# A change to a kernel

A Trainium2 kernel in Tile for eight cores. Each change is traced through the code before it is run; then its result is given, and at the end why.

## The inputs

From the reference program:

~~~python
D_MODEL = 2048
BATCH = 1
SEQ = 512
DEPTH = 1
HEAD_DIM = 128
SB_HEADS = 6
SB_WIDTH = SB_HEADS * HEAD_DIM
SC_GROUPS = 4
SC_WIDTH = SC_GROUPS * HEAD_DIM
GDN_HEADS = 6
GDN_WIDTH = GDN_HEADS * HEAD_DIM
D_MIX = SB_WIDTH + SC_WIDTH + GDN_WIDTH
SC_CONV = 3
GDN_CONV = 4
GDN_CHUNK = 64
SB_BLOCK = 128
D_FF = 4 * D_MODEL
RMS_EPS = 1e-6
L2_EPS = 1e-6
IN_DIM = 3 * SB_WIDTH + 3 * SC_WIDTH + 3 * GDN_WIDTH + GDN_WIDTH + 2 * GDN_HEADS
kernel_name = "hybrid_sb_conv_gdn_block"
_drawn_inputs = setup_float32
def setup_float32(seed: int = 0) -> dict:
    key = jax.random.key(0)
    ks = jax.random.split(key, 14)
    f32 = jnp.float32
    x = jax.random.normal(ks[0], (BATCH, SEQ, D_MODEL), f32)
    norm1_w = 1.0 + 0.02 * jax.random.normal(ks[1], (DEPTH, D_MODEL), f32)
    w_in = jax.random.normal(ks[2], (DEPTH, D_MODEL, IN_DIM), f32) * D_MODEL ** -0.5
    sc_conv_w = jax.random.normal(ks[3], (DEPTH, SC_CONV, SC_WIDTH), f32) * SC_CONV ** -0.5
    gdn_conv_w = jax.random.normal(ks[4], (DEPTH, GDN_CONV, 3 * GDN_WIDTH), f32) * GDN_CONV ** -0.5
    gdn_a_log = jnp.log(jax.random.uniform(ks[5], (DEPTH, GDN_HEADS), f32, 1.0, 16.0))
    dt = jnp.exp(jax.random.uniform(ks[6], (DEPTH, GDN_HEADS), f32, np.log(1e-3), np.log(1e-1)))
    gdn_dt_bias = dt + jnp.log(-jnp.expm1(-dt))
    gdn_norm_w = 1.0 + 0.02 * jax.random.normal(ks[7], (DEPTH, HEAD_DIM), f32)
    w_out = jax.random.normal(ks[8], (DEPTH, D_MIX, D_MODEL), f32) * D_MIX ** -0.5
    norm2_w = 1.0 + 0.02 * jax.random.normal(ks[9], (DEPTH, D_MODEL), f32)
    w_up = jax.random.normal(ks[10], (DEPTH, D_MODEL, D_FF), f32) * D_MODEL ** -0.5
    w_down = jax.random.normal(ks[11], (DEPTH, D_FF, D_MODEL), f32) * D_FF ** -0.5
    final_norm_w = 1.0 + 0.02 * jax.random.normal(ks[12], (D_MODEL,), f32)
    return {"x": x, "norm1_w": norm1_w, "w_in": w_in, "sc_conv_w": sc_conv_w,
            "gdn_conv_w": gdn_conv_w, "gdn_a_log": gdn_a_log, "gdn_dt_bias": gdn_dt_bias,
            "gdn_norm_w": gdn_norm_w, "w_out": w_out, "norm2_w": norm2_w, "w_up": w_up,
            "w_down": w_down, "final_norm_w": final_norm_w}
def setup_float32(seed=0):
    import zlib
    import numpy as np
    out = dict(_drawn_inputs(seed))
    spreads = {}
    factors = {'norm1_w': 2.745,
     'gdn_a_log': 3.216,
     'gdn_norm_w': 30.075,
     'norm2_w': 11.215,
     'final_norm_w': 8.488}
    for name, (base, spread) in spreads.items():
        noise = np.random.default_rng([zlib.crc32(name.encode()), seed]).standard_normal(out[name].shape)
        drawn = base * np.exp(spread * noise) if base else spread * noise
        out[name] = __import__('jax').numpy.asarray(drawn.astype(out[name].dtype))
    for name, factor in factors.items():
        out[name] = (out[name] * factor).astype(out[name].dtype)
    return out
def setup_inputs():
    return {k: jnp.asarray(v).astype(jnp.bfloat16) for k, v in setup_float32(0).items()}
~~~

## The kernel

This version passes the check below. Parts that the changes do not touch are left out, as marked.

~~~python
import contextlib
import numpy as np
import ml_dtypes
from concourse import mybir
import concourse.bass as bass
BF = mybir.dt.bfloat16
F32 = mybir.dt.float32
U16 = mybir.dt.uint16
ALU = mybir.AluOpType
ACT = mybir.ActivationFunctionType
GROUPS = [list(range(8))]
def input_shard_spec():
# ... lines 13 to 18 left out
def _consts():
# ... lines 20 to 22 left out
    mats["ident"] = (r == c)
    mats["triu"] = (r <= c)
    mats["sgt"] = (r > c)
    for s in (1, 2, 4, 8, 16, 32, 64):
        m = ((r // s) % 2 == 0) & (c // s == r // s + 1)
        mats["lv%d" % s] = m | (r == c)
# ... lines 29 to 35 left out
def kernel(tc, ins, outs):
    E = mybir.EngineType
    with (
        tc.sbuf_pool(name="sb", bufs=1) as sb,
        tc.psum_pool(name="ps", bufs=8) as pp,
# ... lines 41 to 45 left out
def _mixer(tc, ins, outs, sb, pp, order):
# ... lines 47 to 56 left out
    def psum(name, dt=F32):
        n = 512 if dt == F32 else 1024
        return pp.tile([128, n], dt, name=name, tag="ps")
    def bcast(dst, srct, **kw):
        with tc.collective(replica_groups=GROUPS, shared_outs=[dst], sems=1) as cc:
            inc = cc.remote_dma_broadcast_einops(dst, srct, remote_sem=cc.sems[0], **kw)
            cc.wait_inc(cc.sems[0], inc, acquire=[dst])
# ... lines 64 to 68 left out
    C = {n: cm[:, k, :] for k, n in enumerate(names)}
    ident = C["ident"]
# ... lines 71 to 73 left out
    for j in range(4):
        if j % 2 == 0:
            xt_ = sb.tile([128, 2, 4, 512], BF, name="x%d" % j, tag="A%d" % (j // 2))
        xp.append(xt_[:, j % 2])
# ... lines 78 to 90 left out
    for t in (1, 0, 2, 4, 3, 5):
        if t in (1, 2, 3):
            wpair = sb.tile([128, 2, 16, 128], BF, name="wp%d" % t, tag="wp%d" % (t - 1))
# ... lines 94 to 96 left out
    def load_w(dst, off, j, n=4):
        nc.sync.dma_start(out=dst[:, n * j:n * j + n, 0:128], in_=w_in[0, 128 * n * j:128 * n * (j + 1), bass.ds(off, 128)].rearrange("(k p) c -> p k c", p=128))
# ... lines 99 to 120 left out
    wout = sb.tile([128, 16, 256], BF, name="wout", tag="wout")
    nc.sync.dma_start(out=wout[:], in_=ins["w_out"][0].rearrange("(k p) c -> p k c", p=128))
# ... lines 123 to 130 left out
    NR = 12 + 6 + 1 + 2
# ... lines 132 to 136 left out
    nc.gpsimd.dma_start(out=abp[:, 0:1], in_=ins["gdn_a_log"][0:1, bass.ds(hh, 1)].to_broadcast((128, 1)))
    nc.gpsimd.dma_start(out=abp[:, 1:2], in_=ins["gdn_dt_bias"][0:1, bass.ds(hh, 1)].to_broadcast((128, 1)))
# ... lines 139 to 142 left out
    def const_tile(shape, v, name, dt=F32, eng=nc.vector):
        t = sb.tile(shape, dt, name=name)
        eng.memset(t[:], v)
# ... lines 146 to 149 left out
    ones = const_tile([128, 128], 1.0, "ones", BF)
# ... lines 151 to 161 left out
    nc.vector.tensor_copy(pm[:], predi[:].to_broadcast((128, 256)))
    ut = {}
    for t in range(3):
        ut[t] = sb.tile([128, 515], BF, name="u%d" % t)
        nc.vector.memset(ut[t][:, 0:3], 0.0)
    warm = psum("warm")
    for _ in range(9):
        nc.tensor.matmul(warm[:], ones[:], wz[:], start=True, stop=True)
    p1p = psum("p1p", BF)
    nc.tensor.transpose(p1p[:, 0:16], prow1[:], ident[0:16, 0:16])
# ... lines 172 to 176 left out
    def stats(j, blocks):
        for tb in blocks:
            jq = sb.tile([128, 512], BF, name="jq", tag="f%d" % tb)
            if tb < 3:
                nc.scalar.activation(jq[:], xp[j][:, tb, :], ACT.Square, accum_out=st[:, tb, j:j + 1])
            else:
                nc.vector.scalar_tensor_tensor(jq[:], xp[j][:, tb, :], 1.0, xp[j][:, tb, :], ALU.mult, ALU.mult, accum_out=st[:, tb, j:j + 1])
    def xpose(j):
        stats(j, (0, 1))
        for g in range(2):
            xtp = psum("xtp", BF)
            for kk in range(2):
                for tb in range(4):
                    nc.tensor.transpose(xtp[:, kk * 512 + tb * 128:kk * 512 + tb * 128 + 128], xp[j][:, tb, (2 * g + kk) * 128:(2 * g + kk + 1) * 128], ident)
            for kk in range(2):
                k = 4 * j + 2 * g + kk
                if k % 4 < 3:
                    nc.vector.tensor_scalar(hT(k), xtp[:, kk * 512:(kk + 1) * 512], pc1[:, k:k + 1], None, ALU.mult)
                else:
                    nc.scalar.activation(hT(k), xtp[:, kk * 512:(kk + 1) * 512], ACT.Copy, scale=pc1[:, k:k + 1])
# ... lines 197 to 200 left out
    def key(j):
        if j == 0:
            kps.append(psum("kps"))
        for k in range(4 * j, 4 * j + 4):
            nc.tensor.matmul(kps[0][:], wt[1][:, k, :], hT(k), start=(k == 0), stop=(k == 15))
    def tok(j):
        if j == 0:
            tps.extend(psum("tps%d" % tb) for tb in range(4))
# ... lines 209 to 220 left out
    pcolp = psum("pcolp", BF)
    nc.tensor.transpose(pcolp[:, 0:NR], prow[:], ident[0:NR, 0:NR])
    rsum = sb.tile([128, 4], F32, name="rsum")
    nc.vector.tensor_reduce(rsum[:], st[:], mybir.AxisListType.X, ALU.add)
    r1 = sb.tile([128, 4], F32, name="r1")
    nc.scalar.activation(r1[:], rsum[:], ACT.Ln, bias=e6[:], scale=1.0 / 2048)
    nc.scalar.activation(r1[:], r1[:], ACT.Exp, scale=-0.5)
    nea = sb.tile([128, 1], F32, name="nea")
    nc.scalar.activation(nea[:], abp[:, 0:1], ACT.Exp)
    dtb = sb.tile([128, 1], F32, name="dtb")
    nc.vector.tensor_copy(dtb[:], abp[:, 1:2])
    nc.vector.tensor_scalar(nea[:], nea[:], -1.0, None, ALU.mult)
    rhl = sb.tile([128, 2, 4], BF, name="rhl")
    nc.vector.tensor_copy(rhl[:, 0, :], r1[:])
    nc.vector.tensor_tensor(rhl[:, 1, :], r1[:], rhl[:, 0, :], ALU.subtract)
    rdg = []
    for u in range(2):
        rd = sb.tile([128, 4, 128], BF, name="rdg%d" % u, tag="h%d" % u)
        nc.vector.tensor_tensor(rd[:], ident.unsqueeze(1).to_broadcast((128, 4, 128)), rhl[:, u, :].unsqueeze(2).to_broadcast((128, 4, 128)), ALU.mult)
        rdg.append(rd)
    pcol = sb.tile([128, NR], F32, name="pcol")
    nc.vector.tensor_copy(pcol[:], pcolp[:, 0:NR])
    tok(2)
    key(3)
    rbp = psum("rbp")
    for u in range(2):
        nc.tensor.matmul(rbp[:], ones[:], rdg[u][:].rearrange("p a b -> p (a b)"), start=(u == 0), stop=(u == 1))
    rbc = sb.tile([128, 512], F32, name="rbc")
    nc.scalar.copy(rbc[:], rbp[:])
# ... lines 250 to 259 stand in the diff
        nc.vector.tensor_scalar(ab[:, :, tb], tps[tb][:, 128:130], r1[:, tb:tb + 1], None, ALU.mult)
    g1 = sb.tile([128, 4], F32, name="g1")
    nc.vector.tensor_scalar(g1[:], ab[:, 0, :], dtb[:, 0:1], 30.0, ALU.add, ALU.min)
    nc.scalar.activation(g1[:], g1[:], ACT.Exp)
    nc.scalar.activation(g1[:], g1[:], ACT.Ln, bias=one[:])
    gg = sb.tile([128, 4], F32, name="gg")
    nc.vector.scalar_tensor_tensor(gg[:], ab[:, 0, :], dtb[:, 0:1], g1[:], ALU.add, ALU.max)
    nc.vector.tensor_scalar(gg[:], gg[:], nea[:, 0:1], None, ALU.mult)
    ghl = sb.tile([128, 2, 4], BF, name="ghl")
    nc.vector.tensor_copy(ghl[:, 0, :], gg[:])
    nc.vector.tensor_tensor(ghl[:, 1, :], gg[:], ghl[:, 0, :], ALU.subtract)
    G = []
    for u in range(2):
        gt = sb.tile([128, 4, 128], BF, name="G%d" % u, tag="h%d" % u)
        nc.vector.tensor_tensor(
            gt[:], C["triu"].unsqueeze(1).to_broadcast((128, 4, 128)),
            ghl[:, u, :].unsqueeze(2).to_broadcast((128, 4, 128)), ALU.mult)
        G.append(gt)
    beta = sb.tile([128, 4], F32, name="beta")
    nc.scalar.activation(beta[:], ab[:, 1, :], ACT.Exp, scale=-1.0)
    sv = sb.tile([128, 4, 128], BF, name="sv")
    for tb in range(4):
        nc.scalar.activation(sv[:, tb, :], tps[tb][:, 0:128], ACT.Copy, scale=r1[:, tb:tb + 1])
    work = []
    def fill(n):
        for _ in range(min(n, len(work))):
            work.pop(0)()
    def queue_proj(t, done, h=None):
        box = []
        sl = slice(0, 512) if h is None else slice(h * 256, (h + 1) * 256)
        n = sl.stop - sl.start
        def mm(k):
            if k == 0:
                box.append(psum("proj%d" % t))
            nc.tensor.matmul(box[0][:, 0:n], wt[t][:, k, :], hT(k)[:, sl], start=(k == 0), stop=(k == 15))
            if k == 15:
# ... lines 296 to 323 stand in the diff
    def evac_z(ps, sl):
        h = sl.start // 256
        nc.vector.tensor_tensor(zraw[:, sl], ps[:, 0:256], rbc[:, sl], ALU.mult)
        e = sb.tile([128, 256], F32, name="ez%d" % h, tag="acc")
# ... lines 328 to 344 stand in the diff
    silu(cp, kT[:], "k")
    nc.vector.tensor_scalar(beta[:], beta[:], 1e30, 1.0, ALU.min, ALU.add)
    nc.vector.reciprocal(beta[:], beta[:])
    fill(9)
    dN = psum("dN")
    for c in range(4):
        for u in range(2):
            nc.tensor.matmul(dN[:, c * 128:(c + 1) * 128], G[u][:, c, :], C["sgt"], start=(u == 0), stop=(u == 1))
    Ds = sb.tile([128, 4, 128], BF, name="Ds", tag="h2")
    nc.scalar.activation(Ds[:].rearrange("p a b -> p (a b)"), dN[:], ACT.Exp)
    nc.vector.tensor_tensor(Ds[:], Ds[:], C["sgt"].unsqueeze(1).to_broadcast((128, 4, 128)), ALU.mult)
    dT = psum("dT")
    for u in range(2):
        nc.tensor.matmul(dT[:], C["sgt"], G[u][:].rearrange("p a b -> p (a b)"), start=(u == 0), stop=(u == 1))
    smp = psum("smp")
    for n, m in enumerate((C["triu"], C["sgt"], ones[:])):
        for u in range(2):
            nc.tensor.matmul(smp[:, 4 * n:4 * n + 4], m, ghl[:, u, :], start=(u == 0), stop=(u == 1))
    eg = sb.tile([128, 12], F32, name="eg")
    nc.scalar.activation(eg[:], smp[:, 0:12], ACT.Exp)
    fill(3)
    ksq = sb.tile([128, 512], BF, name="ksq", tag="ksq")
    nc.scalar.activation(ksq[:], kT[:], ACT.Square)
    kkp = psum("kkp")
    for c in range(4):
        nc.tensor.matmul(kkp[:, c * 128:(c + 1) * 128], kT[:, c * 128:(c + 1) * 128], kT[:, c * 128:(c + 1) * 128], start=True, stop=True)
    ssp = psum("ssp")
    for c in range(4):
        nc.tensor.matmul(ssp[:, c:c + 1], ksq[:, c * 128:(c + 1) * 128], ones[:, 0:1], start=True, stop=True)
    ssk = sb.tile([128, 4], F32, name="ssk")
    nc.vector.tensor_scalar(ssk[:], ssp[:, 0:4], 1e-6, None, ALU.add)
    nrk2 = sb.tile([128, 4], F32, name="nrk2")
    nc.vector.reciprocal(nrk2[:], ssk[:])
    nc.vector.scalar_tensor_tensor(nrk2[:], nrk2[:], -1.0, beta[:], ALU.mult, ALU.mult)
# ... lines 379 to 385 stand in the diff
    bcp = psum("bcp")
    for u in range(2):
        nc.tensor.matmul(bcp[:], ones[:], G[u][:].rearrange("p a b -> p (a b)"), start=(u == 0), stop=(u == 1))
    ebc = sb.tile([128, 512], BF, name="ebc")
    nc.scalar.activation(ebc[:], bcp[:], ACT.Exp)
    ktp = psum("ktp", BF)
    for c in range(4):
        nc.tensor.transpose(ktp[:, c * 128:(c + 1) * 128], kT[:, c * 128:(c + 1) * 128], ident)
    kbs = sb.tile([128, 4], F32, name="kbs")
    nkb = sb.tile([128, 4, 128], BF, name="nkb")
# ... lines 396 to 497 stand in the diff
        h, kbs_ = BANKS[bi]
        z = psum("z%d" % bi)
        zt.append(z)
        n = 0
        for i, kb in enumerate(kbs_):
            q0 = max(kb * 128, h * 256)
            w = (h + 1) * 256 - q0
            nc.tensor.matmul(z[:, n:n + w], sk_[:, kb * 128:(kb + 1) * 128], sq_[:, q0:q0 + w], start=(i == 0), stop=False, skip_group_check=True)
            if kb * 128 == q0:
                nc.tensor.matmul(z[:, n:n + 128], ident, C["mneg"], start=False, stop=False, skip_group_check=True)
            n += w
        t30 = sb.tile([128, 512], F32, name="t30_%d" % bi, tag=("e0", "e1", "acc")[bi])
        nc.vector.tensor_scalar(t30[:, 0:n], z[:, 0:n], 30.0, None, ALU.min)
        nc.scalar.activation(t30[:, 0:n], t30[:, 0:n], ACT.Exp)
        nc.scalar.activation(t30[:, 0:n], t30[:, 0:n], ACT.Ln, bias=one[:])
        sp_ = sb.tile([128, 512], BF, name="spt%d" % bi, tag="f%d" % bi)
        nc.vector.tensor_tensor(sp_[:, 0:n], z[:, 0:n], t30[:, 0:n], ALU.max)
        spt.append(sp_)
    def region(h, kb):
        bi = 0 if h == 0 else 1 + kb // 2
        q0 = max(kb * 128, h * 256)
        off = 0 if kb % 2 == 0 else 256
        return bi, off, q0, (h + 1) * 256 - q0
    def sb_sums(h):
        nk = 2 * h + 2
        for kb in range(nk):
            bi, off, q0, w = region(h, kb)
            for jb in range(kb, nk):
                bj, offj, qj, wj = region(h, jb)
                d = off + qj - q0
                nc.tensor.matmul(zt[bi][:, d:d + wj], C["ntri"] if jb == kb else nones[:], spt[bj][:, offj:offj + wj], start=False, stop=(jb == nk - 1), skip_group_check=True)
        for bi, (hb, kbs_) in enumerate(BANKS):
            if hb == h:
                n = 512 if kbs_ == (0, 1) and h == 1 else 384
                w_ = sb.tile([128, 512], BF, name="wT%d" % bi, tag="h%d" % bi)
                nc.scalar.activation(w_[:, 0:n], zt[bi][:, 0:n], ACT.Exp)
                wT.append(w_)
    ysend = [sb.tile([128, 2, 256], BF, name="ysend%d" % h) for h in range(2)]
    def sb_out(h):
        hsl = slice(h * 256, (h + 1) * 256)
        yp = psum("yp%d" % h)
        nk = 2 * h + 2
        for kb in range(nk):
            bi, off, q0, w = region(h, kb)
# ... lines 542 to 547 stand in the diff
        S = st_["S"]
        vnp = psum("vnp")
        st_["vnp"] = vnp
        nc.tensor.matmul(vnp[:, 0:128], TT[pr][:, cc_, :], vb[:, c, :], start=True, stop=(c == 0))
        if c > 0:
            nc.tensor.matmul(vnp[:, 0:128], nWT[:, c, :], S[:], start=False, stop=True)
        vn = sb.tile([128, 128], BF, name="vn%d" % c, tag="vn", bufs=2)
        nc.vector.tensor_copy(vn[:], vnp[:, 0:128])
        st_["vn"] = vn
    def scan_b(c):
        pr, cc_ = c // 2, c % 2
        S, vn, vnp = st_["S"], st_["vn"], st_["vnp"]
        if c < 3:
            nc.tensor.matmul(vnp[:, 128:256], kdc[:, c, :], vn[:], start=True, stop=True)
            Sn = sb.tile([128, 128], BF, name="S%d" % c, tag="S", bufs=2)
            if c == 0:
                nc.vector.tensor_copy(Sn[:], vnp[:, 128:256])
            else:
                nc.vector.scalar_tensor_tensor(Sn[:], S[:], eg[:, 8 + c:9 + c], vnp[:, 128:256], ALU.mult, ALU.add)
        if cc_ == 0:
            st_["op"] = psum("op")
        osl = st_["op"][:, cc_ * 128:(cc_ + 1) * 128]
        nc.tensor.matmul(osl, vn[:], AT[:, c, :], start=True, stop=(c == 0))
        if c > 0:
            nc.tensor.matmul(osl, S[:], qd[:, c * 128:(c + 1) * 128], start=False, stop=True)
        if c < 3:
            st_["S"] = Sn
    ozs = {}
    def norm_a(pr):
        hsl = slice(pr * 256, (pr + 1) * 256)
        op = st_["op"]
        osq = sb.tile([128, 256], BF, name="osq%d" % pr)
        nc.scalar.activation(osq[:], op[:, 0:256], ACT.Square)
        oz = sb.tile([128, 256], F32, name="oz%d" % pr, tag="oz%d" % pr)
        nc.vector.tensor_tensor(oz[:], op[:, 0:256], zg[:, hsl], ALU.mult)
        ozs[pr] = oz, osq
    def norm_b(pr):
        hsl = slice(pr * 256, (pr + 1) * 256)
        oz, osq = ozs[pr]
        mp = psum("mp")
        nc.tensor.matmul(mp[:, 0:256], c13[:], qsq[:, hsl], start=True, stop=False)
        nc.tensor.matmul(mp[:, 0:256], meanm[:], osq[:], start=False, stop=True)
        rr = sb.tile([128, 256], F32, name="rr%d" % pr, tag="rr%d" % pr)
        nc.scalar.activation(rr[:], mp[:, 0:256], ACT.Ln, bias=e10[:])
        nc.scalar.activation(rr[:], rr[:], ACT.Exp, scale=-0.5)
        nc.vector.tensor_tensor(oz[:], oz[:], sgz[pr][:], ALU.mult)
        nc.vector.tensor_tensor(ysend[pr][:, 0, :], oz[:], rr[:], ALU.mult)
        nc.vector.copy_predicated(ysend[pr][:, 0, :], pm[:], ysc[1][:, hsl])
    yT = []
    def send_y(h):
# ... lines 598 to 612 stand in the diff
        if part != 1:
            ops[h, m] = psum("op%d%d" % (h, m))
        ps = ops[h, m]
        for r in range(8) if part is None else range(4 * part, 4 * part + 4):
            for jj in range(2):
                kb = r if jj == 1 else (10 + r if r < 6 else r + 2)
                nc.tensor.matmul(ps[:, 0:256], wout[:, kb, msl], yT[h][:, r, jj, :], start=(r == 0 and jj == 0), stop=False)
        if part == 0:
            return
        for b in range(2):
            nc.tensor.matmul(ps[:, b * 128:(b + 1) * 128], xo[:, 2 * h + b, msl], ident, start=False, stop=(b == 1))
        if m == 0:
            xs1 = sb.tile([128, 2, 256], BF, name="xs1_%d" % h)
            xr = sb.tile([128, 2, 256], BF, name="xr1_%d" % h, tag=("f0", "f1")[h])
            ops[h] = xs1, xr
# ... lines 628 to 664 stand in the diff
        x1T = []
        x1o = sb.tile([128, 4, 256], BF, name="x1o", tag="e0")
        def send_x(h):
            xf = sb.tile([128, 8, 2, 256], BF, name="x1T%d" % h, tag="A%d" % (2 + h))
            bcast(xf[:], ops[h][0][:], repeat="R p j t -> S p R j t")
            x1T.append(xf)
        def x_own(h):
            xtp1 = psum("xtp1", BF)
            for b in range(2):
                for m in range(2):
                    nc.tensor.transpose(xtp1[:, b * 256 + m * 128:b * 256 + (m + 1) * 128], ops[h][1][:, m, b * 128:(b + 1) * 128], ident)
            nc.vector.tensor_copy(x1o[:, 2 * h:2 * h + 2, :].rearrange("p a b -> p (a b)"), xtp1[:, 0:512])
        send_x(0)
        send_y(1)
        x_own(0)
        x1f = sb.tile([128, 4, 256], BF, name="x1f", tag="e1")
        fwp = psum("fwp")
        nc.tensor.matmul(fwp[:, 0:256], C["sel8"][0:8, :], fw8[:], start=True, stop=True)
        fw = sb.tile([128, 256], F32, name="fw")
        nc.scalar.copy(fw[:], fwp[:, 0:256])
        blk8f = sb.tile([128, 128], F32, name="blk8f")
        nc.vector.tensor_copy(blk8f[:], C["blk8"])
        act = [sb.tile([128, 8, 256], BF, name="act%d" % h) for h in range(2)]
        r2 = sb.tile([128, 4], F32, name="r2")
        s2 = sb.tile([128, 4], F32, name="s2")
        for h in range(2):
            for f in range(8):
# ... lines 692 to 697 stand in the diff
                    bcast(x1f[:], x1o[:], rearrange="R (S a) t e -> S (a R) t e")
                ps = psum("up")
                for k in range(16):
                    nc.tensor.matmul(ps[:, 0:256], wup[:, k, f * 128:(f + 1) * 128], x1T[h][:, k // 2, k % 2, :], start=(k == 0), stop=(k == 15))
                rl = sb.tile([128, 256], F32, name="rl", tag=("oz0", "oz1", "rr0")[f % 3])
                nc.scalar.activation(rl[:], ps[:, 0:256], ACT.Relu)
                nc.vector.tensor_tensor(act[h][:, f, :], rl[:], rl[:], ALU.mult)
                if h == 1 and f == 2:
                    for b in range(4):
                        jk = sb.tile([128, 256], BF, name="jk", tag="jk", bufs=2)
                        nc.scalar.activation(jk[:], x1f[:, b, :], ACT.Square, accum_out=s2[:, b:b + 1])
                if h == 1 and f == 4:
                    s2p = psum("s2p")
                    nc.tensor.matmul(s2p[:, 0:4], blk8f[:], s2[:], start=True, stop=True)
                    nc.vector.tensor_scalar(r2[:], s2p[:, 0:4], 1.0 / 2048, 1e-6, ALU.mult, ALU.add)
                    nc.vector.reciprocal(r2[:], r2[:])
        rcvs = {}
# ... lines 715 to 721 stand in the diff
                for f in range(8):
                    wv = wdn[f // 2][:, f % 2, :]
                    if last:
                        mv = wv.rearrange("p (c u e) -> p c u e", c=8, u=2)[:, (n % 2) * 4:(n % 2) * 4 + 4, n // 2, :]
                    else:
                        mv = wv[:, n * 512:(n + 1) * 512]
                    nc.tensor.matmul(ps[:], act[b // 2][:, f, (b % 2) * 128:(b % 2) * 128 + 128], mv, start=(f == 0), stop=(f == 7))
                    if f == 2 and b > 0 and n == 2:
                        fin_a(b - 1)
                    if f == 2 and b > 0 and n == 3:
                        fin_b(b - 1)
                        send_out(b - 1)
                dst = part[:, n // 2, (n % 2) * 4:(n % 2) * 4 + 4, :].rearrange("p c e -> p (c e)") if last else part[:, n * 512:(n + 1) * 512]
                if n % 2 == 0:
                    nc.vector.tensor_copy(dst, ps[:])
                else:
                    nc.scalar.copy(dst, ps[:])
                if last and n % 2 == 1:
                    bcast(rcv[:, n // 2], part[:, n // 2], rearrange="R (S a) c e -> S (a c) R e")
            if not last:
                bcast(rcv[:], part[:], rearrange="R (S a) (c e) -> S (a c) R e", sizes={"e": 256})
        fins = {}
        def fin_a(b):
            last = b == 3
            rcv = rcvs[b]
            x2 = sb.tile([128, 256], F32, name="x2", tag="x2", bufs=2)
            fp = psum("fp")
            for u in range(2):
                usl = slice(u * 128, (u + 1) * 128)
                if u == 0 or last:
                    for r in range(8):
                        nc.tensor.matmul(fp[:, usl], ident, rcv[:, u, r, :] if last else rcv[:, r, usl], start=(r == 0), stop=(r == 7))
                    src = fp[:, usl]
                else:
                    fs = sb.tile([128, 128], F32, name="fs", tag="rr1")
                    nc.vector.tensor_reduce(fs[:], rcv[:, :, usl].rearrange("p r e -> p e r"), mybir.AxisListType.X, ALU.add)
                    src = fs[:]
                nc.vector.scalar_tensor_tensor(x2[:, usl], src, r2[:, b:b + 1], x1f[:, b, usl], ALU.mult, ALU.add)
            ss = sb.tile([128, 1], F32, name="ss", tag="ss", bufs=2)
            jk2 = sb.tile([128, 256], BF, name="jk2", tag="jk", bufs=2)
            nc.scalar.activation(jk2[:], x2[:], ACT.Square, accum_out=ss[:])
            fins[b] = x2, ss
        def fin_b(b):
            x2, ss = fins[b]
            fsp = psum("fsp")
            nc.tensor.matmul(fsp[:, 0:1], blk8f[:], ss[:], start=True, stop=True)
            rf = sb.tile([128, 1], F32, name="rf", tag="rf", bufs=2)
            nc.scalar.activation(rf[:], fsp[:, 0:1], ACT.Ln, bias=e6[:], scale=1.0 / 2048)
            nc.scalar.activation(rf[:], rf[:], ACT.Exp, scale=-0.5)
            of = sb.tile([128, 256], BF, name="of", tag="of", bufs=2)
            nc.vector.scalar_tensor_tensor(of[:], x2[:], rf[:, 0:1], fw[:], ALU.mult, ALU.mult)
            fins[b] = of
        def send_out(b):
            of = fins[b]
            oall = sb.tile([128, 8, 256], BF, name="oall%d" % b, tag=("oal", "wtok")[b % 2])
            bcast(oall[:], of[:], repeat="R p e -> S p R e")
# ... lines 778 to 786 left out
~~~

## The check

Each version is built for the chip and then run in the instruction-level simulator with its race detector on. The run must end, and the outputs must be finite and agree with the reference within bounds. A version can fail by a data race, a semaphore race, a deadlock, NaN or inf, wrong values, a read of memory that it has not written, or a refusal by the build. The simulator fills memory that was never written with NaN and refuses most reads of bytes that still belong to an earlier tile. Tile gives a tile its slot at its first write; tiles of one tag take their slots in the order in which the code first writes them, while other ready work may be reordered; a deadlock over slots is found when the kernel is built.

## Change 1, to the kernel above

~~~diff
--- before.py
+++ after.py
@@ -250,10 +250,10 @@
     tok(3)
     order.close()
     order.enter_context(tc.manual_schedule(engines={E.PE, E.Pool, E.SP}))
-    diag = sb.tile([128, 12, 128], BF, name="diag")
-    for k in (4, 5, 6, 7, 0, 1, 2, 3, 8, 9, 10, 11):
+    diag = sb.tile([128, 8, 128], BF, name="diag")
+    for k in (4, 5, 6, 7, 8, 9, 10, 11):
         eng = nc.vector if 4 <= k < 8 else nc.gpsimd
-        eng.tensor_scalar(diag[:, k, :], ident, pcol[:, k:k + 1], None, ALU.mult)
+        eng.tensor_scalar(diag[:, k - 4, :], ident, pcol[:, k:k + 1], None, ALU.mult)
     nc.vector.tensor_tensor(ut[1][:, 3:515], kps[0][:], rbc[:], ALU.mult)
     ab = sb.tile([128, 2, 4], F32, name="ab")
     for tb in range(4):
@@ -296,28 +296,28 @@
                 done(box[0], sl)
         for k in range(16):
             work.append(lambda k=k: mm(k))
-    def conv(t):
+    def conv(t, c0=0, n=512):
         ps = psum("conv%d" % t)
         for i in range(4):
-            nc.tensor.matmul(ps[:], diag[:, 4 * t + i, :], ut[t][:, i:i + 512], start=(i == 0), stop=(i == 3))
+            nc.tensor.matmul(ps[:, 0:n], diag[:, 4 * t + i - 4, :], ut[t][:, c0 + i:c0 + i + n], start=(i == 0), stop=(i == 3))
         return ps
     def sigmoid(src, name, n=512):
-        e = sb.tile([128, n], F32, name=name, tag="acc")
+        e = sb.tile([128, n], F32, name=name, tag="acc", bufs=1)
         nc.scalar.activation(e[:], src, ACT.Exp, scale=-1.0)
         nc.vector.tensor_scalar(e[:], e[:], 1e30, None, ALU.min)
         nc.scalar.activation(e[:], e[:], ACT.Ln, bias=one[:])
         nc.scalar.activation(e[:], e[:], ACT.Exp, scale=-1.0)
         return e
-    def silu(cp, dst, name):
-        e = sigmoid(cp[:], "e" + name)
-        nc.vector.tensor_tensor(dst, cp[:], e[:], ALU.mult)
+    def silu(cp, dst, name, n=512):
+        e = sigmoid(cp[:, 0:n], "e" + name, n)
+        nc.vector.tensor_tensor(dst, cp[:, 0:n], e[:], ALU.mult)
     def evac_u(t):
-        return lambda ps, sl: nc.vector.tensor_tensor(ut[t][:, 3:515], ps[:], rbc[:], ALU.mult)
+        return lambda ps, sl: nc.vector.tensor_tensor(ut[t][:, 3 + sl.start:3 + sl.stop], ps[:, 0:sl.stop - sl.start], rbc[:, sl], ALU.mult)
     sq_ = sb.tile([128, 512], BF, name="sbq")
     sk_ = sb.tile([128, 512], BF, name="sbk")
     zraw = sb.tile([128, 512], BF, name="zraw")
     def evac_sq(ps, sl):
-        nc.vector.scalar_tensor_tensor(sq_[:], ps[:], 128.0 ** -0.5, rbc[:], ALU.mult, ALU.mult)
+        nc.vector.scalar_tensor_tensor(sq_[:, sl], ps[:, 0:256], 128.0 ** -0.5, rbc[:, sl], ALU.mult, ALU.mult)
     def evac_sk(ps, sl):
         nc.vector.tensor_tensor(sk_[:, sl], ps[:, 0:256], rbc[:, sl], ALU.mult)
     sgz = [None, None]
@@ -328,17 +328,17 @@
         nc.vector.tensor_scalar(e[:], zraw[:, sl], -80.0, None, ALU.max)
         nc.scalar.activation(e[:], e[:], ACT.Exp, scale=-1.0)
         nc.scalar.activation(e[:], e[:], ACT.Ln, bias=one[:])
-        sgz[h] = sb.tile([128, 256], F32, name="sgz%d" % h, tag=("ch", "ksq")[h])
+        sgz[h] = sb.tile([128, 256], F32, name="sgz%d" % h, tag=("e1", "ksq")[h])
         nc.scalar.activation(sgz[h][:], e[:], ACT.Exp, scale=-1.0)
         nc.vector.tensor_scalar(zg[:, sl], zraw[:, sl], pcol[:, 18:19], None, ALU.mult)
-        nc.vector.tensor_tensor(ysc[0][:, sl], accs[0][:, sl], sk_[:, sl], ALU.mult)
-        nc.vector.tensor_tensor(ysc[1][:, sl], accs[1][:, sl], zraw[:, sl], ALU.mult)
     ysc = [sb.tile([128, 512], BF, name="ysc%d" % j) for j in range(2)]
     accs = [None, None]
     zg = sb.tile([128, 512], BF, name="zg")
     queue_proj(0, evac_u(0))
-    queue_proj(2, evac_u(2))
-    queue_proj(4, evac_sq)
+    queue_proj(2, evac_u(2), 0)
+    queue_proj(4, evac_sq, 0)
+    queue_proj(5, evac_sk, 0)
+    queue_proj(3, evac_z, 0)
     fill(4)
     cp = conv(1)
     kT = sb.tile([128, 512], BF, name="kT")
@@ -379,7 +379,7 @@
     nM = sb.tile([128, 4, 128], BF, name="nM", tag="h3")
     for c in range(4):
         nc.vector.scalar_tensor_tensor(nM[:, c, :], kkp[:, c * 128:(c + 1) * 128], nrk2[:, c:c + 1], Ds[:, c, :], ALU.mult, ALU.mult)
-    fill(3)
+    fill(6)
     DTi = sb.tile([128, 4, 128], BF, name="DTi")
     nc.scalar.activation(DTi[:].rearrange("p a b -> p (a b)"), dT[:], ACT.Exp)
     nc.gpsimd.tensor_tensor(DTi[:], DTi[:], C["triu"].unsqueeze(1).to_broadcast((128, 4, 128)), ALU.mult)
@@ -396,102 +396,14 @@
     kdc = sb.tile([128, 4, 128], BF, name="kdc")
     ktv = ktp[:, 0:512].rearrange("p (c d) -> p c d", c=4)
     fill(4)
-    TT = [None, None]
-    Tn = [None, None]
-    qT = sb.tile([128, 512], BF, name="qT")
-    qsq = sb.tile([128, 512], BF, name="qsq")
-    qd = sb.tile([128, 512], BF, name="qd")
-    AT = sb.tile([128, 4, 128], BF, name="AT")
-    vT = sb.tile([128, 512], BF, name="vT", tag="ksq")
-    vb = sb.tile([128, 4, 128], BF, name="vb")
-    rk = sb.tile([128, 4], F32, name="rk")
-    for s in (1, 2, 4, 8, 16, 32, 64):
-        Rs = []
-        for pr in range(2):
-            rp = psum("rp")
-            for c in range(2):
-                sl = slice(c * 128, (c + 1) * 128)
-                rhs = ident if s == 1 else TT[pr][:, c, :]
-                nc.tensor.matmul(rp[:, sl], ident, ident, start=True, stop=False)
-                nc.tensor.matmul(rp[:, sl], nM[:, 2 * pr + c, :], rhs, start=False, stop=True)
-            R = sb.tile([128, 2, 128], BF, name="R_%d_%d" % (s, pr), tag="R%d" % pr, bufs=2)
-            nc.vector.tensor_tensor(
-                R[:], rp[:, 0:256].rearrange("p (c d) -> p c d", c=2),
-                C["lv%d" % s].unsqueeze(1).to_broadcast((128, 2, 128)), ALU.mult)
-            Rs.append(R)
-            fill(1)
-        if s == 1:
-            nc.vector.tensor_tensor(kbs[:], nrk2[:], eg[:, 0:4], ALU.mult)
-            nc.vector.tensor_tensor(nkb[:], ktv, kbs[:].unsqueeze(2).to_broadcast((128, 4, 128)), ALU.mult)
-        if s == 2:
-            nc.vector.tensor_tensor(kdc[:], ktv, eg[:, 4:8].unsqueeze(2).to_broadcast((128, 4, 128)), ALU.mult)
-        for pr in range(2):
-            R = Rs[pr]
-            tp = psum("tp")
-            for c in range(2):
-                if s > 1:
-                    nc.tensor.matmul(tp[:, c * 128:(c + 1) * 128], Tn[pr][:, c, :], R[:, c, :], start=True, stop=True)
-            if s < 64:
-                for c in range(2):
-                    rhs = ident if s == 1 else Tn[pr][:, c, :]
-                    nc.tensor.matmul(tp[:, 256 + c * 128:256 + (c + 1) * 128], R[:, c, :], rhs, start=True, stop=True)
-            if s == 1:
-                TT[pr] = R
-            else:
-                nt = sb.tile([128, 2, 128], BF, name="TT_%d_%d" % (s, pr), tag="TT%d" % pr, bufs=2)
-                nc.scalar.copy(nt[:].rearrange("p a b -> p (a b)"), tp[:, 0:256])
-                TT[pr] = nt
-            if s < 64:
-                nt2 = sb.tile([128, 2, 128], BF, name="T_%d_%d" % (s, pr), tag="T%d" % pr, bufs=2)
-                cpy = nc.scalar.copy if pr == 0 else nc.vector.tensor_copy
-                cpy(nt2[:].rearrange("p a b -> p (a b)"), tp[:, 256:512])
-                Tn[pr] = nt2
-            fill(1)
-        if s == 1:
-            cq = conv(0)
-            silu(cq, qT[:], "q")
-        if s == 4:
-            nc.scalar.activation(qsq[:], qT[:], ACT.Square, scale=1.024)
-            nc.gpsimd.tensor_tensor(qd[:], qT[:], ebc[:], ALU.mult)
-            qkp = psum("qkp")
-            for c in range(4):
-                nc.tensor.matmul(qkp[:, c * 128:(c + 1) * 128], kT[:, c * 128:(c + 1) * 128], qT[:, c * 128:(c + 1) * 128], start=True, stop=True)
-            nc.vector.tensor_tensor(AT[:].rearrange("p a b -> p (a b)"), qkp[:], DTi[:].rearrange("p a b -> p (a b)"), ALU.mult)
-            nc.scalar.activation(rk[:], ssk[:], ACT.Ln)
-            nc.scalar.activation(rk[:], rk[:], ACT.Exp, scale=-0.5)
-            nc.vector.tensor_tensor(rk[:], rk[:], beta[:], ALU.mult)
-        if s == 8:
-            cv = conv(2)
-            silu(cv, vT[:], "v")
-        if s == 32:
-            vtp = psum("vtp", BF)
-            for c in range(4):
-                nc.tensor.transpose(vtp[:, c * 128:(c + 1) * 128], vT[:, c * 128:(c + 1) * 128], ident)
-            nc.vector.tensor_tensor(vb[:], vtp[:, 0:512].rearrange("p (c d) -> p c d", c=4), rk[:].unsqueeze(2).to_broadcast((128, 4, 128)), ALU.mult)
-    fill(len(work))
-    nWT = sb.tile([128, 4, 128], BF, name="nWT")
-    for pr in range(2):
-        wp = psum("wp")
-        for c in range(2):
-            nc.tensor.matmul(wp[:, c * 128:(c + 1) * 128], nkb[:, 2 * pr + c, :], TT[pr][:, c, :], start=True, stop=True)
-        nc.scalar.copy(nWT[:, 2 * pr:2 * pr + 2, :].rearrange("p a b -> p (a b)"), wp[:, 0:256])
-    def sc_acc(j, a0, a1):
-        ch = sb.tile([128, 514], BF, name="ch%d" % j, tag="ch")
-        nc.gpsimd.memset(ch[:, 0:2], 0.0)
-        nc.gpsimd.tensor_tensor(ch[:, 2:514], a0, a1, ALU.mult)
-        acc = sb.tile([128, 512], F32, name="acc%d" % j)
-        tmp = sb.tile([128, 512], F32, name="tmp%d" % j, tag="tmp")
-        scl = 128.0 ** 0.5 if j == 1 else 1.0
-        nc.gpsimd.tensor_scalar(acc[:], ch[:, 0:512], pcol[:, 12 + 3 * j:13 + 3 * j], scl, ALU.mult, ALU.mult)
-        for i in (1, 2):
-            nc.gpsimd.tensor_scalar(tmp[:], ch[:, i:i + 512], pcol[:, 12 + 3 * j + i:13 + 3 * j + i], scl, ALU.mult, ALU.mult)
-            nc.gpsimd.tensor_tensor(acc[:], acc[:], tmp[:], ALU.add)
-        return acc
-    accs[0] = sc_acc(0, ut[0][:, 3:515], ut[1][:, 3:515])
-    accs[1] = sc_acc(1, sq_[:], ut[2][:, 3:515])
-    for h in range(2):
-        queue_proj(5, evac_sk, h)
-        queue_proj(3, evac_z, h)
+    def pool_fma(dst, src, w, n):
+        tmp = sb.tile([128, n], F32, name="tmp", tag="tmp")
+        nc.gpsimd.tensor_scalar(tmp[:], src, w, None, ALU.mult)
+        nc.gpsimd.tensor_tensor(dst, dst, tmp[:], ALU.add)
+    cq = sb.tile([128, 512], F32, name="cq", tag="e0")
+    nc.gpsimd.tensor_scalar(cq[:], ut[0][:, 0:512], pcol[:, 0:1], None, ALU.mult)
+    for i in (1, 2, 3):
+        pool_fma(cq[:], ut[0][:, i:i + 512], pcol[:, i:i + 1], 512)
     BANKS = [(0, (0, 1)), (1, (0, 1)), (1, (2, 3))]
     zt, spt, wT = [], [], []
     def sb_z(bi):
@@ -542,6 +454,113 @@
             nc.tensor.matmul(yp[:, 256 - w:256], sv[:, kb, :], wT[bi][:, off:off + w], start=(kb == 0), stop=(kb == nk - 1))
         nc.scalar.copy(ysend[h][:, 1, :], yp[:, 0:256])
         nc.vector.copy_predicated(ysend[h][:, 1, :], pm[:], ysc[0][:, hsl])
+    TT = [None, None]
+    Tn = [None, None]
+    qT = sb.tile([128, 512], BF, name="qT")
+    qsq = sb.tile([128, 512], BF, name="qsq")
+    qd = sb.tile([128, 512], BF, name="qd")
+    AT = sb.tile([128, 4, 128], BF, name="AT")
+    vT = sb.tile([128, 512], BF, name="vT", tag="ksq")
+    vb = sb.tile([128, 4, 128], BF, name="vb")
+    rk = sb.tile([128, 4], F32, name="rk")
+    def v_out(h):
+        vtp = psum("vtp", BF)
+        for c in range(2):
+            nc.tensor.transpose(vtp[:, c * 128:(c + 1) * 128], vT[:, h * 256 + c * 128:h * 256 + (c + 1) * 128], ident)
+        nc.vector.tensor_tensor(vb[:, 2 * h:2 * h + 2, :], vtp[:, 0:256].rearrange("p (c d) -> p c d", c=2), rk[:, 2 * h:2 * h + 2].unsqueeze(2).to_broadcast((128, 2, 128)), ALU.mult)
+    for s in (1, 2, 4, 8, 16, 32, 64):
+        Rs = []
+        for pr in range(2):
+            rp = psum("rp")
+            for c in range(2):
+                sl = slice(c * 128, (c + 1) * 128)
+                rhs = ident if s == 1 else TT[pr][:, c, :]
+                nc.tensor.matmul(rp[:, sl], ident, ident, start=True, stop=False)
+                nc.tensor.matmul(rp[:, sl], nM[:, 2 * pr + c, :], rhs, start=False, stop=True)
+            R = sb.tile([128, 2, 128], BF, name="R_%d_%d" % (s, pr), tag="R%d" % pr, bufs=2)
+            nc.vector.tensor_tensor(
+                R[:], rp[:, 0:256].rearrange("p (c d) -> p c d", c=2),
+                C["lv%d" % s].unsqueeze(1).to_broadcast((128, 2, 128)), ALU.mult)
+            Rs.append(R)
+            fill(2)
+        if s == 1:
+            nc.vector.tensor_tensor(kbs[:], nrk2[:], eg[:, 0:4], ALU.mult)
+            nc.vector.tensor_tensor(nkb[:], ktv, kbs[:].unsqueeze(2).to_broadcast((128, 4, 128)), ALU.mult)
+        if s == 2:
+            nc.vector.tensor_tensor(kdc[:], ktv, eg[:, 4:8].unsqueeze(2).to_broadcast((128, 4, 128)), ALU.mult)
+        for pr in range(2):
+            R = Rs[pr]
+            tp = psum("tp")
+            for c in range(2):
+                if s > 1:
+                    nc.tensor.matmul(tp[:, c * 128:(c + 1) * 128], Tn[pr][:, c, :], R[:, c, :], start=True, stop=True)
+            if s < 64:
+                for c in range(2):
+                    rhs = ident if s == 1 else Tn[pr][:, c, :]
+                    nc.tensor.matmul(tp[:, 256 + c * 128:256 + (c + 1) * 128], R[:, c, :], rhs, start=True, stop=True)
+            if s == 1:
+                TT[pr] = R
+            else:
+                nt = sb.tile([128, 2, 128], BF, name="TT_%d_%d" % (s, pr), tag="TT%d" % pr, bufs=2)
+                nc.scalar.copy(nt[:].rearrange("p a b -> p (a b)"), tp[:, 0:256])
+                TT[pr] = nt
+            if s < 64:
+                nt2 = sb.tile([128, 2, 128], BF, name="T_%d_%d" % (s, pr), tag="T%d" % pr, bufs=2)
+                cpy = nc.scalar.copy if pr == 0 else nc.vector.tensor_copy
+                cpy(nt2[:].rearrange("p a b -> p (a b)"), tp[:, 256:512])
+                Tn[pr] = nt2
+            fill(2)
+        if s == 2:
+            silu(conv(2, 0, 256), vT[:, 0:256], "v0", 256)
+        if s == 4:
+            silu(cq, qT[:], "q")
+            nc.scalar.activation(rk[:], ssk[:], ACT.Ln)
+            nc.scalar.activation(rk[:], rk[:], ACT.Exp, scale=-0.5)
+            nc.vector.tensor_tensor(rk[:], rk[:], beta[:], ALU.mult)
+        if s == 8:
+            v_out(0)
+        if s == 32:
+            sb_z(0)
+        if s == 16:
+            nc.scalar.activation(qsq[:], qT[:], ACT.Square, scale=1.024)
+            nc.gpsimd.tensor_tensor(qd[:], qT[:], ebc[:], ALU.mult)
+            qkp = psum("qkp")
+            for c in range(4):
+                nc.tensor.matmul(qkp[:, c * 128:(c + 1) * 128], kT[:, c * 128:(c + 1) * 128], qT[:, c * 128:(c + 1) * 128], start=True, stop=True)
+            nc.vector.tensor_tensor(AT[:].rearrange("p a b -> p (a b)"), qkp[:], DTi[:].rearrange("p a b -> p (a b)"), ALU.mult)
+    fill(len(work))
+    nWT = sb.tile([128, 4, 128], BF, name="nWT")
+    for pr in range(2):
+        wp = psum("wp")
+        for c in range(2):
+            nc.tensor.matmul(wp[:, c * 128:(c + 1) * 128], nkb[:, 2 * pr + c, :], TT[pr][:, c, :], start=True, stop=True)
+        nc.scalar.copy(nWT[:, 2 * pr:2 * pr + 2, :].rearrange("p a b -> p (a b)"), wp[:, 0:256])
+    chs = [sb.tile([128, 514], BF, name="ch%d" % j) for j in range(2)]
+    scw = sb.tile([128, 6], F32, name="scw")
+    nc.gpsimd.tensor_scalar(scw[:, 0:3], pcol[:, 12:15], 1.0, None, ALU.mult)
+    nc.gpsimd.tensor_scalar(scw[:, 3:6], pcol[:, 15:18], 128.0 ** 0.5, None, ALU.mult)
+    for j in range(2):
+        accs[j] = sb.tile([128, 512], F32, name="sacc%d" % j)
+        nc.gpsimd.memset(chs[j][:, 0:2], 0.0)
+    def sc_acc(j, h):
+        a0, a1 = (ut[0], ut[1]) if j == 0 else (sq_, ut[2])
+        sl = slice(h * 256, h * 256 + 256)
+        us = slice(h * 256 + 3, h * 256 + 259)
+        nc.gpsimd.tensor_tensor(chs[j][:, 2 + h * 256:258 + h * 256], a0[:, us] if j == 0 else a0[:, sl], a1[:, us], ALU.mult)
+        nc.gpsimd.tensor_scalar(accs[j][:, sl], chs[j][:, sl], scw[:, 3 * j:3 * j + 1], None, ALU.mult)
+        for i in (1, 2):
+            pool_fma(accs[j][:, sl], chs[j][:, h * 256 + i:h * 256 + i + 256], scw[:, 3 * j + i:3 * j + i + 1], 256)
+    def sc_out(h):
+        sl = slice(h * 256, h * 256 + 256)
+        nc.vector.tensor_tensor(ysc[0][:, sl], accs[0][:, sl], sk_[:, sl], ALU.mult)
+        nc.vector.tensor_tensor(ysc[1][:, sl], accs[1][:, sl], zraw[:, sl], ALU.mult)
+    sc_acc(0, 0)
+    sc_acc(1, 0)
+    sc_acc(0, 1)
+    queue_proj(2, evac_u(2), 1)
+    queue_proj(4, evac_sq, 1)
+    queue_proj(5, evac_sk, 1)
+    queue_proj(3, evac_z, 1)
     st_ = {"S": None}
     def scan_a(c):
         pr, cc_ = c // 2, c % 2
@@ -598,15 +617,13 @@
         yf = sb.tile([128, 8, 2, 256], BF, name="yT%d" % h, tag="yT%d" % h)
         bcast(yf[:], ysend[h][:], repeat="R p j t -> S p R j t")
         yT.append(yf)
-    def dummy(n):
-        d = psum("dummy")
-        for _ in range(n):
-            nc.tensor.matmul(d[:], ones[:], sq_[:], start=True, stop=True)
     wdn = []
-    for q in range(4):
-        wd = sb.tile([128, 2, 2048], BF, name="wdn%d" % q, tag=("A0", "A1", "wp0", "wp1")[q])
+    def load_wdn(q):
+        wd = sb.tile([128, 2, 2048], BF, name="wdn%d" % q, tag=("A0", "A1", "wp0", "wout")[q])
         nc.sync.dma_start(out=wd[:], in_=ins["w_down"][0, 256 * q:256 * q + 256, :].rearrange("(k p) c -> p k c", p=128))
         wdn.append(wd)
+    for q in range(3):
+        load_wdn(q)
     ops = {}
     def out_proj(h, m, part=None):
         msl = slice(m * 128, (m + 1) * 128)
@@ -628,37 +645,39 @@
         xs1, xr = ops[h]
         nc.scalar.activation(xs1[:, m, :], ps[:, 0:256], ACT.Copy, scale=pcol[:, 19 + m:20 + m])
         nc.vector.tensor_copy(xr[:, m, :], ps[:, 0:256])
-    fill(4)
     scan_a(0)
+    fill(5)
+    scan_b(0)
+    sb_sums(0)
     fill(6)
-    scan_b(0)
-    fill(6)
-    sb_z(0)
     scan_a(1)
     fill(5)
+    sc_out(0)
+    sb_out(0)
     scan_b(1)
-    fill(6)
-    scan_a(2)
-    fill(5)
     norm_a(0)
-    sb_sums(0)
-    scan_b(2)
     fill(6)
     norm_b(0)
-    sb_out(0)
+    send_y(0)
+    silu(conv(2, 256, 256), vT[:, 256:512], "v1", 256)
     fill(10)
-    send_y(0)
+    sc_acc(1, 1)
+    fill(16)
+    v_out(1)
     sb_z(1)
     sb_z(2)
+    scan_a(2)
+    fill(8)
+    scan_b(2)
+    fill(4)
     scan_a(3)
-    fill(12)
+    fill(len(work))
     scan_b(3)
-    fill(4)
-    dummy(6)
     out_proj(0, 0)
     out_proj(0, 1)
     norm_a(1)
     sb_sums(1)
+    sc_out(1)
     norm_b(1)
     sb_out(1)
     def rest():
@@ -692,6 +711,7 @@
                 if h == 0 and f == 2:
                     out_proj(1, 0)
                     out_proj(1, 1)
+                    load_wdn(3)
                     send_x(1)
                 if h == 0 and f == 3:
                     x_own(1)
@@ -715,7 +735,7 @@
         def down(b):
             last = b == 3
             part = sb.tile([128, 2, 8, 128] if last else [128, 2048], BF, name="part%d" % b, tag=("wp2", "yT0")[b % 2])
-            rcv = sb.tile([128, 2, 8, 128] if last else [128, 8, 256], BF, name="rcv%d" % b, tag=("yT1", "wout")[b % 2])
+            rcv = sb.tile([128, 2, 8, 128] if last else [128, 8, 256], BF, name="rcv%d" % b, tag=("yT1", "wp1")[b % 2])
             rcvs[b] = rcv
             for n in range(4):
                 ps = psum("dn")
~~~

### Trace

1. Hunks in order.
 - `diag` shrinks from 12 to 8 columns, indexed `k - 4`.
 - `conv` takes `c0, n`, `sigmoid` gains `bufs=1`, and `silu`, `evac_u` and `evac_sq` take slices.
 - `sgz[0]` moves from tag `ch` to `e1`. The `ysc` products leave `evac_z`. Projections 2, 4, 5, 3 are queued by halves.
 - A fill rises from 3 to 6. `cq` (tag `e0`) and `pool_fma` (tag `tmp`) are new on Pool, and the old `sc_acc` goes.
 - The doubling loop moves below `sb_out`, with fills of 2 and split `vT`/`vb`. `chs`, `scw`, the `sacc` tiles in `accs` and `sc_out` are new.
 - `dummy` goes; `wdn[3]` moves to tag `wout` and loads late. The scan sequence is reordered.
 - `rcv` for odd `b` uses tag `wp1`.

2. Is a `diag` column unwritten or misplaced? k=4..11 writes 0..7. `4 * t + i - 4` reads 0..3 for t=1 and 4..7 for t=2. `conv(0)` is gone; its weights `pcol[:, 0:4]` now multiply shifted `ut[0]` windows on Pool. Same taps, same offsets i=0..3.

3. Does `cq` read `ut[0]` before its projection? Work items: proj 0 is 1–16, then half 0 of 2 (17–32), 4 (33–48), 5 (49–64), 3 (65–80). Fills before `cq` are 4+9+3+6+4 = 26, so item 16 has issued `evac_u(0)` with `sl` 0:512, writing columns 3:515. Columns 0:3 come from the memset. All four windows, ending at 515, are written.

4. Do loop readers come after their producers? Each `s` consumes 4×2 = 8 items. The totals are s=1: 34, s=2: 42, s=4: 50, s=8: 58, s=16: 66, s=32: 74, s=64: 80 (drained).
 - `conv(2, 0, 256)` at s=2 reads `ut[2]` columns 0..258; item 32 wrote 3:259.
 - `sb_z(0)` at s=32 reads `sk_[:, 0:256]` (item 64) and `sq_[:, 0:256]` (item 48). Its kb=1 piece has q0=128 and w=128, so it stays inside half 0.
 - `v_out(0)` at s=8 needs `rk` (s=4) and `vT[:, 0:256]` (s=2). `AT` at s=16 needs `qT` (s=4).
 Every order holds.

5. Does the second queue run out of step? It holds 64 items: 2, 4, 5, 3 for half 1. Fills are 5+6+5 = 16, +6 = 22, +10 = 32, +16 = 48, +8 = 56, +4 = 60, then the rest.
 - `conv(2, 256, 256)` stands after 22, and `ut[2][:, 259:515]` came with item 16. It reads 256..514, the first three columns from half 0.
 - `sc_acc(1, 1)` stands after 32 and needs `sq_` half 1 (item 32).
 - `sb_z(1)` and `sb_z(2)` stand after 48; `sb_z(2)` needs `sk_` half 1 (item 48), `sb_z(1)` only `sq_` half 1 (item 32).
 - `v_out(1)` precedes `scan_a(2)`, the first reader of `vb[:, 2]`.
 - `norm_a(1)` and `sc_out(1)` follow the drain, so `zg` and `zraw` half 1 exist.

6. Are `chs` bytes read unwritten? Half 0 reads columns 0..257 over i=0, 1, 2, covered by memset 0:2 and the write 2:258. Half 1 reads 256..513: 256:258 from half 0, the rest from the write 258:514. `accs[j][:, sl]` is written by the tensor_scalar before `pool_fma` reads it. `scw` holds taps 12..14 and, scaled, 15..17, as the former `scl` factor did. All operands are SBUF, and the Trainium skill forbids GpSimd only PSUM. Each core stays on its own partitions, so the skill's warning about another core's partitions does not apply.

7. Do `ysc` readers come after `sc_out`? `sc_out(0)` precedes `sb_out(0)` and `norm_b(0)`; `sc_out(1)` precedes `norm_b(1)` and `sb_out(1)`. `sb_out(0)` needs `wT[0]`, appended by `sb_sums(0)` earlier. `norm_b(0)` takes `sgz[0]`, made at item 80 in the loop.

8. Can a shared tag be overwritten or deadlock?
 - `e0`: `cq` (last read s=4), `t30_0` (s=32), `x1o`.
 - `e1`: `sgz[0]` (last read `norm_b(0)`), `t30_1` in the later `sb_z(1)`, `x1f`.
 - `ksq`: `ksq`, then `vT` from s=2 to `v_out(1)`, then `sgz[1]` at the final drain. The long-lived `vT` is read out before item 64, so the first write of `sgz[1]` waits only on earlier work.
 - `acc`: ek, ev0, eq, ez0, ev1, `t30_2`, ez1; each is finished before the next in code order. `bufs=1` equals the pool value.
 - `f0`: `spt[0]` ends in `sb_sums(0)`, before `xr1_0`. `sb_sums(1)` reads `f1` and `f2` only.

9. Is PSUM overcommitted under the fixed PE order? During s=32 the holders are `zt[0]`, one open projection, two `rp` and two `tp`: six of eight, the `rp` and `tp` freed by already-issued readers. Later `zt[1]`, `zt[2]`, `op`, `vnp` and a projection make five, the projection ending before two `out_proj` tiles. `op` of half 0 is read by `norm_a(0)` before `scan_b(2)` opens the next. No request needs a slot whose holder waits on an instruction behind the requester.

10. Are the weight buffers reused too early? `wp1` carries weights for t=2 and 4, still pending when `load_wdn(0..2)` issue; those three take `A0`, `A1` and `wp0`, the last holding t=1 and 0, already consumed. `load_wdn(3)` writes `wout` after `out_proj(1, 0)` and `out_proj(1, 1)`, its last readers. Both tiles are 8192 bytes. `rcv` at 4096 bytes fits `wp1`, whose matmuls end at the drain. Arriving peer data is covered by `shared_outs=[dst]`, with the slot's release tracked by Tile; the handshake itself is not printed.

11. Does space grow? `diag` gives back 1024 bytes; the one `ch` slot becomes two, about 1028 more, and `scw` adds 24. `sacc` replaces `acc0`/`acc1`. Growth is near zero; the total cannot be formed.

12. Does Pool's fixed order block itself? Its new work follows its producers in code: `cq` after item 16, `sc_acc(1, 1)` after item 32. If `send_y(0)` occupies Pool first, its inputs come from earlier instructions, so the delay ends. The removed `dummy` matmuls fed nothing.

13. Forecast: nothing was found to fail. The riskiest new access is the first write of `sgz[1]` into `ksq` while the split `vT` is alive; `v_out(1)` ahead of `fill(len(work))` closes it. The remaining doubt is slot space and the collective's handshake, which is not printed. A pass is expected.

Verdict before the run: it passes the check (chance of passing: 83 in 100).

### Result

The version passed the check.

## Why change 1 passed

A near version read memory that it had not written, or went out of bounds:

~~~text
concourse.bass_interp.WorkerFailure: Worker process crashed during simulation: 1 (exit code 1), 2 (exit code 1), 3 (exit code 1), 4 (exit code 1), 5 (exit code 1), 6 (exit code 1), 7 (exit code 1), 8 (exit code 1)
Worker 1 raised RuntimeError: Attempt to read data for sbuf tensor ysc1_489 (id: 77) accessed memory that's uninitialized
(The other workers' errors are in this exception's `raised`, and on stderr.)
~~~

From that version to this one:

~~~diff
--- before.py
+++ after.py
@@ -678,6 +678,6 @@
     norm_a(1)
     sb_sums(1)
+    sc_out(1)
     norm_b(1)
-    sc_out(1)
     sb_out(1)
     def rest():
~~~

It holds because every `ysc` half is written, in code order, before the predicated copy that reads it. The change removes both products from `evac_z` and puts them in `sc_out(h)`, so the caller's order now has to supply them.

The tightest place is the end of the second half: `sc_out(1)` writes `ysc[1][:, 256:512]`, and `norm_b(1)` reads it in `nc.vector.copy_predicated(ysend[pr][:, 0, :], pm[:], ysc[1][:, hsl])`. In the passing version `sc_out(1)` stands before `norm_b(1)`; its own inputs, `sk_`, `zraw` and `accs` of half 1, exist after `fill(len(work))` and `sc_acc(1, 1)`.

The near version differs only in putting `sc_out(1)` after `norm_b(1)`. There the copy is traced first, with no earlier write of columns 256 to 511 to depend on; the message names `ysc1_489` as read while uninitialized. The reading line is this copy: `ysc[1]` is read only in `norm_b`, and the half that `norm_b(0)` reads was written by `sc_out(0)`; `sb_out(1)` reads `ysc[0]` and came after `sc_out(1)` there too.

In the kernel before the change, `evac_z` wrote both products, and the queue was drained before `norm_b(1)`. The deciding rule, that a read sees only writes the code traced earlier, comes from the code and the message.

On a chip. No chip run of this version is shown, and a pass in the simulator leaves that open.

The trace in hindsight. The forecast was right. Step 7 decided it: "`sc_out(1)` precedes `norm_b(1)` and `sb_out(1)`" is exactly the order that the near version broke. Step 13 ranked another access, `sgz[1]` in `ksq`, as the riskiest; that one also closes, with `vT` read out after 48 items and `sgz[1]` written at the 64th. The recounted fills agree: 26 before `cq`, 8 per doubling step to 80, then 16, 22, 32, 48, 56, 60. One detail of step 10 is false, without effect: the matmuls that read `wp1`, those of projections 2 and 4, end at item 32 of the second queue, in `fill(10)`, and not at the drain. Steps 10 and 11 left the collective's handshake and the space total open, as unprinted; the pass settles both for the simulator and the build only.

To carry over. When a product moves out of a queued callback into a function called by hand, check for each half that the call stands before every reader of its output, the predicated copies included.
